# A change to a kernel

A Trainium2 kernel in raw Bass. Each change is traced through the code before it is run; then its result is given, and at the end why.

## The inputs

From the reference program:

~~~python
D_MODEL = 1024
BATCH = 1
SEQ = 1024
DEPTH = 1
BRANCH_WIDTH = D_MODEL // 2
HEAD_DIM = 64
N_BRANCH = 4
CONV_WIDTH_A = BRANCH_WIDTH
CONV_K = 3
NSA_HEADS = BRANCH_WIDTH // HEAD_DIM
NSA_KV_GROUPS = 2
NSA_REP = NSA_HEADS // NSA_KV_GROUPS
NSA_WIDTH = NSA_HEADS * HEAD_DIM
KV_WIDTH = NSA_KV_GROUPS * HEAD_DIM
CMP_BLOCK = 32
CMP_STRIDE = 16
SLC_BLOCK = 64
SLC_TOPN = 16
WIN = 512
Q_BLOCK = 128
NEG = -1e30
FORCE = 1e6
POOL_WINDOWS = (2, 4, 8, 16)
POOL_GROUPS = len(POOL_WINDOWS)
POOL_GROUP_DIM = BRANCH_WIDTH // POOL_GROUPS
POOL_WIDTH = BRANCH_WIDTH
SGU_CHUNK = 128
SGU_GROUPS = 4
SGU_WIDTH = BRANCH_WIDTH
SGU_GROUP_DIM = SGU_WIDTH // SGU_GROUPS
D_FF = 2816
FF_CONV_K = 3
RMS_EPS = 1e-6
IN_SPLITS = (CONV_WIDTH_A, CONV_WIDTH_A, CONV_WIDTH_A, NSA_WIDTH, 6 * KV_WIDTH, 3 * NSA_HEADS,
             POOL_WIDTH, 2 * SGU_WIDTH, N_BRANCH * D_MODEL)
N_IN = sum(IN_SPLITS)
kernel_name = 'hybrid_gated_parallel_mixer'
_drawn_inputs = setup_inputs
def setup_inputs(seed: int = 0) -> dict:
    key = jax.random.key(seed)
    k = jax.random.split(key, 20)
    f32 = jnp.float32
    nrm = lambda kk, shape: jax.random.normal(kk, shape, f32)
    L = DEPTH
    return {
        'x': nrm(k[0], (BATCH, SEQ, D_MODEL)),
        'norm1_g': 1.0 + 0.1 * nrm(k[1], (L, D_MODEL)),
        'w_in': nrm(k[2], (L, D_MODEL, N_IN)) * D_MODEL ** -0.5,
        'conv_a_w': nrm(k[3], (L, CONV_K, CONV_WIDTH_A)) * CONV_K ** -0.5,
        'qk_norm_g': 1.0 + 0.1 * nrm(k[4], (L, 4, HEAD_DIM)),
        'cmp_pe': 0.5 * nrm(k[5], (L, 2, CMP_BLOCK, HEAD_DIM)),
        'cmp_w1': nrm(k[6], (L, 2, CMP_BLOCK * HEAD_DIM, HEAD_DIM)) * (CMP_BLOCK * HEAD_DIM) ** -0.5,
        'cmp_w2': nrm(k[7], (L, 2, HEAD_DIM, HEAD_DIM)) * HEAD_DIM ** -0.5,
        'pool_w': nrm(k[8], (L, POOL_GROUPS, POOL_GROUP_DIM, POOL_GROUP_DIM)) * POOL_GROUP_DIM ** -0.5,
        'pool_scale': 1.0 + 0.1 * nrm(k[9], (L, POOL_WIDTH)),
        'sgu_norm_g': 1.0 + 0.1 * nrm(k[10], (L, SGU_WIDTH)),
        'sgu_w': nrm(k[11], (L, SGU_GROUPS, SGU_CHUNK, SGU_CHUNK)) * SGU_CHUNK ** -0.5,
        'sgu_b': 1.0 + 0.1 * nrm(k[12], (L, SGU_GROUPS, SGU_CHUNK)),
        'w_branch': nrm(k[13], (L, N_BRANCH, BRANCH_WIDTH, D_MODEL)) * BRANCH_WIDTH ** -0.5,
        'w_o': nrm(k[14], (L, D_MODEL, D_MODEL)) * D_MODEL ** -0.5,
        'norm2_g': 1.0 + 0.1 * nrm(k[15], (L, D_MODEL)),
        'w_up': nrm(k[16], (L, D_MODEL, 2 * D_FF)) * D_MODEL ** -0.5,
        'conv_ff_w': nrm(k[17], (L, FF_CONV_K, D_FF)) * FF_CONV_K ** -0.5,
        'w_down': nrm(k[18], (L, D_FF, D_MODEL)) * D_FF ** -0.5,
    }
def setup_inputs(seed=0):
    import zlib
    import numpy as np
    out = dict(_drawn_inputs(seed))
    spreads = {}
    factors = {'qk_norm_g': 8.0, 'sgu_norm_g': 2.76}
    for name, (base, spread) in spreads.items():
        noise = np.random.default_rng([zlib.crc32(name.encode()), seed]).standard_normal(out[name].shape)
        drawn = base * np.exp(spread * noise) if base else spread * noise
        out[name] = __import__('jax').numpy.asarray(drawn.astype(out[name].dtype))
    for name, factor in factors.items():
        out[name] = (out[name] * factor).astype(out[name].dtype)
    return out
~~~

## The kernel

This version passes the check below. Parts that the changes do not touch are left out, as marked.

~~~python
from contextlib import ExitStack
import numpy as np
import concourse.bass as bass
from concourse import mybir
ALU = mybir.AluOpType
ACT = mybir.ActivationFunctionType
F32 = mybir.dt.float32
F32R = mybir.dt.float32r
BF16 = mybir.dt.bfloat16
AX = mybir.AxisListType.X
P = 128
S = 1024
DM = 1024
BW = 512
HD = 64
GROUPS = 2
REP = 4
CMP_STRIDE = 16
CMP_BLOCK = 32
WIN = 512
D_FF = 2816
EPS = 1e-6
NEG = -1e30
POOL_WINDOWS = (2, 4, 8, 16)
TT = S // P
KT = DM // P
BK = BW // P
FT = D_FF // P
HALF = 512
NCMP = (S - CMP_BLOCK) // CMP_STRIDE + 1
CW = NCMP + 1
L16 = CMP_BLOCK // 2
KV = GROUPS * HD
COL_Q = 3 * BW
COL_KV = COL_Q + BW
COL_GATE = COL_KV + 6 * KV
COL_POOL = COL_GATE + 3 * GROUPS * REP
COL_SGU = COL_POOL + BW
COL_MERGE = COL_SGU + 2 * BW
QW = REP * HD
GW = 3 * REP
PW = QW + 6 * HD + GW
SPLITS = 7
SPLIT_ORDER = (6, 0, 2, 3, 1, 4, 5)
POOL_SPLITS = (4, 5)
SPLIT_DMAS = {c: 2 if 2 <= c < 6 else 1 for c in SPLIT_ORDER}
CHAIN_TURN = 8 * TT + 11 + 2 * 3 * TT + 1
C_CA = 0
C_CF = C_CA + 3 * BK
C_PS = C_CF + 3 * FT
CHAN = C_PS + BK
DMA_SCRATCH = 2048
SBUF_BASE = 16512
SBUF_LOW = (DMA_SCRATCH - 16384) / 1024
KB = 1024
DIRECT = 2
SEVENS = FT - DIRECT
NB = 4
class Chain:
    def __init__(self, eng, sem):
        self.eng, self.sem, self.n, self.base, self.at = eng, sem, 0, 0, 0
    def enter(self, i, per_turn):
        self.base, self.at, self.per_turn = i * per_turn, self.n, per_turn
    def leave(self, turns):
        assert self.n - self.at == self.per_turn, (self.n - self.at, self.per_turn)
        self.n, self.base = self.at + turns * self.per_turn, 0
    def mark(self, ins):
        ins.then_inc(self.sem, 1)
        self.n += 1
    def wait(self):
        self.eng.wait_ge(self.sem, self.base + self.n)
    def link(self, ins):
        self.mark(ins)
        self.wait()
STAGES = (("merge1", 16, 16), ("conv", 12, 12), ("merge0", 16, 16), ("v", 4, 0), ("pool", 4, 4), ("merge2", 16, 16),
          ("u", 4, 4), ("merge3", 16, 16), ("wo", 8, 0), ("ff", 0, 0))
PIECE = {name: sum(n for _, n, _ in STAGES[:i]) for i, (name, _, _) in enumerate(STAGES)}
CHUNK = {name: sum(n for _, _, n in STAGES[:i]) for i, (name, _, _) in enumerate(STAGES)}
def after(eng, semaphore, base, n):
    if n > 0:
        eng.wait_ge(semaphore, base + n)
TILE_ORDER = list(range(TT - 1, -1, -1))
COMPRESS = (3, 6, 10)
def attention_tasks():
    tasks = []
    for i in TILE_ORDER:
        first = max(0, i - WIN // P)
        tasks.append((i, "slc", 0, (i + 1) * P, i + 1))
        tasks.append((i, "win", first * P, (i + 1 - first) * P, i + 1 - first))
        tasks.append((i, "cmp", 0, CW, 1))
    return tasks
def attention_pieces(keys):
    pieces = []
    for c in range(0, keys, HALF):
        w = min(HALF, keys - c)
        heads = min(REP, HALF // w)
        heads = REP if heads == REP else 2 if heads >= 2 else 1
        pieces += [(r, heads, c, w) for r in range(0, REP, heads)]
    return pieces
LAG = 3
LEAD = 12
RING = 4
MAXIMA = 4
def attention_slots(tasks):
    units = [(n, j) for n, t in enumerate(tasks) for j in range(t[4])]
    pieces = [(n,) + p for n, t in enumerate(tasks) for p in attention_pieces(t[3])]
    first_unit = [units.index((n, 0)) for n in range(len(tasks))]
    last_unit = [first_unit[n] + tasks[n][4] - 1 for n in range(len(tasks))]
    slots, at = [], 0
    for u in range(len(units) + LAG + 4):
        slot = dict(n=u, pieces=[], unit=None, values=None, turn=None, sum=None, final=None, evacuate=None)
        ahead = units[min(u, len(units) - 1)][0] + MAXIMA - 1
        while at < len(pieces) and pieces[at][0] <= ahead and (tasks[pieces[at][0]][1] != "cmp" or u > COMPRESS[2]) and (
                first_unit[pieces[at][0]] <= u + 3 or at <= u + LEAD and len(slot["pieces"]) < 2):
            slot["pieces"].append((at,) + pieces[at])
            at += 1
        if u < len(units):
            slot["unit"] = (u,) + units[u]
        if LAG <= u < len(units) + LAG:
            slot["values"] = (u - LAG,) + units[u - LAG]
        for n, last in enumerate(last_unit):
            if last + LAG == u:
                slot["evacuate"] = n
            if last + LAG + 1 == u:
                slot["turn"] = n
            if last + LAG + 2 == u and n % 3 == 2:
                slot["sum"] = n // 3
            if last + LAG + 3 == u and n % 3 == 2:
                slot["final"] = n // 3
        slots.append(slot)
    assert at == len(pieces)
    return slots, last_unit, len(units), len(pieces)
def build(nc, x, norm1_g, w_in, conv_a_w, qk_norm_g, cmp_pe, cmp_w1, cmp_w2, pool_w, pool_scale,
          sgu_norm_g, sgu_w, sgu_b, w_branch, w_o, norm2_g, w_up, conv_ff_w, w_down, out):
    tasks = attention_tasks()
    slots, last_unit, UNITS, PIECES = attention_slots(tasks)
    NT = len(tasks)
    piece_end = [0] * NT
    for slot in slots:
        for at, n, *_ in slot["pieces"]:
            piece_end[n] = at + 1
    wide = [n for n, t in enumerate(tasks) if t[3] > HALF]
    both_at, BOTH = {n: k for k, n in enumerate(wide)}, len(wide)
    BRANCH = {"cmp": 0, "slc": 1, "win": 2}
    with ExitStack() as ctx:
        def place(name, at_kb, shape, dt):
            return nc.alloc_sbuf_tensor_at(name, shape, dt, offset=SBUF_BASE + int(at_kb * KB))
        def sem(name):
            return ctx.enter_context(nc.semaphore(name))
        actT_h = place("actT_h", 0, [P, KT, S], F32R)
        actT_l = place("actT_l", 32, [P, KT, S], F32R)
        outb_h = place("outb_h", 64, [P, BK, S], F32R)
        outb_l = place("outb_l", 80, [P, BK, S], F32R)
        x_in = place("x_in", 64, [P, TT, DM], F32)
        w1 = place("w1", 72, [P, 2, L16, HD], F32)
        kcT = place("kcT", 88, [P, 2, S], F32)
        raw = place("raw", 96, [P, 2, 1024], F32)
        kv_raw = place("kv_raw", 190, [P, 4, 12 * HD], F32)
        wp_h = place("wp_h", 104, [P, KT, PW], F32R)
        wp_l = place("wp_l", 104 + KT * PW * 4 / KB, [P, KT, PW], F32R)
        pT = place("pT", 104, [P, RING, HALF], F32)
        pT_h = place("pT_h", 112, [P, RING, HALF], F32R)
        pT_l = place("pT_l", 120, [P, RING, HALF], F32R)
        shift = place("shift", 128, [P, MAXIMA, REP, P], F32R)
        oT = place("oT", 136, [HD + 1, 2, HALF], F32)
        o_gated = place("o_gated", 140.5, [P, 4, REP * HD], F32)
        qT = place("qT", 146, [P, REP, S], F32R)
        kAB = place("kAB", 162, [P, 4, S], F32R)
        v_h = place("v_h", 178, [P, 2, TT, HD + 1], F32R)
        v_l = place("v_l", 182.0625, [P, 2, TT, HD + 1], F32R)
        xn = place("xn", 146, [P, 2, DM], F32)
        norm1_b = place("norm1_b", 154, [P, DM], F32)
        squares = place("squares", 162, [P, DM], F32)
# ... lines 174 to 235 left out
        def small(name, shape, dt=F32):
            n = int(np.prod(shape[1:])) * (2 if dt == BF16 else 4)
            t = place(name, cur[0], shape, dt)
            cur[0] += -(-n // 32) * 32 / KB
            assert cur[0] <= 207.8, cur[0]
            return t
        ident = small("ident", [P, P])
        identb = small("identb", [P, P], BF16)
        tri = small("tri", [P, P], BF16)
# ... lines 245 to 270 left out
        bank = ctx.enter_context(nc.psum_tensor("bank", [P, 8, HALF], F32))
# ... lines 272 to 320 left out
        gated = sem("gated")
        summed = sem("summed")
        pool_chain = sem("pool_chain")
        final_done = sem("final_done")
        oh_done = sem("oh_done")
        ol_done = sem("ol_done")
        piece_loaded = [sem("piece_loaded0"), sem("piece_loaded1")]
        ph_done = sem("ph_done")
# ... lines 329 to 394 left out
        def wp_piece(t, c):
            if c < 2:
                return t[:, 4 * c:4 * c + 4, 0:QW]
            if c < 6:
                return t[:, 2 * (c - 2):2 * (c - 2) + 2, QW:QW + 6 * HD]
            return t[:, :, QW + 6 * HD:PW]
        def raw_piece(c):
            if c < 2:
                return raw[:, c, 0:4 * QW].rearrange("p (k n) -> p k n", k=4)
            if c < 6:
                return kv_raw[:, c - 2, :].rearrange("p (k n) -> p k n", k=2)
            return graw[:, :, :]
        def wo_low(k):
            return wo_l0[:, k, :] if k < 2 else wo_l2[:, k - 2, :]
        def turned_tile(first_bank, t):
            b = first_bank + 2 * (t % 2)
            return bank[:, b:b + 2, :].rearrange("p b (k n) -> p (b k) n", n=P)
        MIXED = ((), (0, 1, 2, 3), (4, 5, 6, 7), ())
# ... lines 413 to 415 left out
        def corner(a, k0, half):
            return a[:, k0:k0 + 4, half * HALF:(half + 1) * HALF]
        b11, b12, b21, b22 = ((corner(actT_h, 4 * i, j), corner(actT_l, 4 * i, j)) for i in range(2) for j in range(2))
        t1, t2, t3, t4 = ((h[:, :, :], l[:, :, :]) for h, l in ((t1_h, t1_l), (t2_h, t2_l), (t3_h, t3_l), (t4_h, t4_l)))
        def first_op(u):
            return u * 4 if isinstance(u, int) and u <= DIRECT else u * 7 - DIRECT * 3
        def tap(u, j):
            at = u + (C_CF + j * FT)
            return chan[:, at:at + 1] if isinstance(u, int) else chan[:, bass.ds(at, 1)]
        block = ctx.enter_context(nc.Block())
        @block.sync
        def _(sp):
# ... lines 428 to 440 left out
            for g in range(GROUPS):
                if g:
                    sp.wait_ge(wpl_done, g * (SPLITS - len(POOL_SPLITS)))
                    sp.wait_ge(wpl_pool, g * len(POOL_SPLITS))
                for c in SPLIT_ORDER:
                    if c < 2:
# ... lines 447 to 459 left out
                if g == 0:
                    sp.wait_ge(xn_done, 4)
                    for j in range(2):
                        for half in range(2):
                            rows = cmp_w1[0, j, half * L16 * HD:(half + 1) * L16 * HD, :]
                            sp.dma_start(w1[half * HD:(half + 1) * HD, j, :, :],
                                          rows.rearrange("(l d) e -> d l e", d=HD)).then_inc(w1_loaded, 16)
            sp.wait_ge(wpl_done, GROUPS * (SPLITS - len(POOL_SPLITS)))
            def load(m, slot, dst, src):
                sp.wait_ge(pl_done, m + 1)
                sp.sem_inc(passed, 1)
                sp.dma_start(dst, src).then_inc(piece_loaded[slot], 16)
            def ring_piece(slot, k=KT):
                return raw[:, slot, 0:k * P].rearrange("p (k n) -> p k n", k=k)
            def load_merge(b, turn, m0):
                g0 = [sp_value((turn * 2 + a) * P + (COL_MERGE + b * DM)) for a in range(2)]
                y0 = [sp_value((turn * 2 + a) * P) for a in range(2)]
                wb = w_branch[0, b].rearrange("(k p) n -> p k n", p=P)
                for a in range(2):
                    load(turn * 4 + (m0 + 2 * a), 0, ring_piece(0), w_in_k[:, :, bass.ds(g0[a], P)])
                    load(turn * 4 + (m0 + 2 * a + 1), 1, ring_piece(1, BK), wb[:, :, bass.ds(y0[a], P)])
            def sp_value(v):
                return v if isinstance(v, int) else sp.snap(v)
# ... lines 483 to 517 left out
            def up_columns(u):
                for i, col in enumerate((u * P, u * P + D_FF)):
                    at = bass.ds(sp_value(col), P)
                    sp.dma_start(ring_piece(i), w_up_k[:, :, at]).then_inc(fw_loaded, 16)
            def down_rows(u):
                at = bass.ds(sp_value(u * (P * DM)), P * DM)
                sp.dma_start(wd_raw[:, :], w_down_flat[at].rearrange("(p n) -> p n", p=P)).then_inc(wd_loaded, 16)
# ... lines 525 to 547 left out
        def _(pool):
            nc.gpsimd.memset(ident[:, :], 0.0).then_inc(consts_made, 1)
            nc.gpsimd.memset(tri[:, :], 0.0).then_inc(consts_made, 1)
            nc.gpsimd.memset(wstart[:, :], 0.0).then_inc(consts_made, 1)
# ... lines 552 to 566 left out
            pool.wait_ge(consts_made, 11)
            nc.gpsimd.tensor_copy(identb[:, :], ident[:, :]).then_inc(consts_made, 1)
            with pool.Fori(0, GROUPS) as g:
                for m, c in enumerate(POOL_SPLITS):
# ... lines 571 to 573 left out
                for m, c in enumerate(POOL_SPLITS):
                    pool.wait_ge(wph_pool, g * len(POOL_SPLITS) + m + 1)
                    nc.gpsimd.tensor_tensor(wp_piece(wp_l, c), raw_piece(c), wp_piece(wp_h, c).bitcast(F32),
                                            ALU.subtract).then_inc(wpl_pool, 1)
                for slot in slots:
# ... lines 579 to 589 left out
                    if slot["sum"] is not None:
# ... lines 591 to 594 left out
                        pool.wait_ge(pool_chain, g * TT + i + 1)
                        nc.gpsimd.tensor_tensor(o[0], o[0], o[2], ALU.add).then_inc(summed, 1)
                pool.wait_ge(ol_done, g * TT + TT)
            pool.wait_ge(v_mm, TT)
            nc.gpsimd.iota(pool_t16[:, :], pattern=[[1, 16]], base=1, channel_multiplier=0,
# ... lines 600 to 603 left out
            def whole(out_, b, k):
                return nc.gpsimd.tensor_tensor(out_, b[0][:, k, :].bitcast(F32), b[1][:, k, :].bitcast(F32), ALU.add)
            def minus(out_, a, b):
                return nc.gpsimd.tensor_tensor(out_, a, b, ALU.subtract)
# ... lines 608 to 640 left out
        def _(act):
            def input_squares(t):
                act.wait_ge(x_loaded[t], 16)
                if t:
                    act.wait_ge(sq_done, t)
                nc.scalar.activation(squares[:, :], x_in[:, t, :], ACT.Square,
                        accum_out=ssq[:, t:t + 1]).then_inc(sq_done, 1)
# ... lines 648 to 660 left out
            with act.Fori(0, GROUPS) as g:
# ... lines 662 to 665 left out
                def evacuate_transposes(t):
                    act.wait_ge(qkT_done, g * TT + t + 1)
                    nc.scalar.activation(qT[:, :, t * P:(t + 1) * P],
                                         bank[:, 4, :].rearrange("p (r n) -> p r n", r=REP), ACT.Copy)
                    kc = bank[:, 6, 0:2 * P].rearrange("p (j n) -> p j n", j=2)
                    nc.scalar.activation(kcT[0:HD, :, t * P:(t + 1) * P], kc[0:HD, :, :], ACT.Copy)
                    lo = CMP_STRIDE if t == 0 else 0
                    nc.scalar.activation(kcT[HD:P, :, t * P + lo - CMP_STRIDE:(t + 1) * P - CMP_STRIDE],
                                         kc[HD:P, :, lo:P], ACT.Copy).then_inc(evq_done, 1)
# ... lines 675 to 714 left out
                for slot in slots:
# ... lines 716 to 731 left out
                    if slot["final"] is not None:
                        i = slot["final"]
                        act.wait_ge(final_done, g * TT + i + 1)
                        q0 = TILE_ORDER[i] * P
                        nc.scalar.activation(outb_h[:, bass.ds(g * 2, 2), q0:q0 + P],
# ... lines 737 to 739 left out
            def high(m, slot, dst, src):
                act.wait_ge(piece_loaded[slot], (m // 2) * 16 + 16 if isinstance(m, int) else m)
                nc.scalar.activation(dst, src, ACT.Copy).then_inc(ph_done, 1)
            def high_ring(turn, per, m, c, slot):
                act.wait_ge(piece_loaded[slot], turn * (per // 2 * 16) + (m // 2 * 16 + 16))
                act.wait_ge(mm_done, turn * per + (c + 1))
                nc.scalar.activation(ring_h[:, slot, :], raw[:, slot, :], ACT.Copy).then_inc(ph_done, 1)
            def merge(b, turn, m0, c0, t0, last=False, beside=None, beside_at=0):
                sig = sig_0 if b == 0 else sig_all
                for a in range(2):
# ... lines 750 to 776 left out
            def value_weights():
                for c in range(4):
                    high(PIECE["v"] + c, c % 2, wv_h[:, 2 * c:2 * c + 2, :],
                            raw[:, c % 2, :].rearrange("p (k n) -> p k n", k=2))
# ... lines 781 to 791 left out
            def pool_out(q):
                act.wait_ge(pooly_mm, q + 1)
                nc.scalar.activation(outb_h[:, q, :], flat[:, (2 + q % 2) * 1024:(3 + q % 2) * 1024], ACT.Copy,
                                     scale=chan[:, C_PS + q:C_PS + q + 1]).then_inc(obh_done, 1)
# ... lines 796 to 812 left out
            def gate_out(q):
                act.wait_ge(mix_done, q + 1)
                nc.scalar.activation(outb_h[:, q, :], sgu_u[:, q, :], ACT.Copy).then_inc(obh_done, 1)
# ... lines 816 to 861 left out
            def sum_of_squares(t):
                act.wait_ge(x2_done, t + 1)
                if t:
                    act.wait_ge(sq_done, TT + t)
                nc.scalar.activation(squares2[:, :], x2[:, t, :], ACT.Square, accum_out=ssq[:, t:t + 1]).then_inc(sq_done, 1)
            def root(t0, t1, count):
                act.wait_ge(xa_done, TT + count)
                nc.scalar.activation(x2a[:, 1, t0:t1], x2a[:, 0, t0:t1], ACT.Sqrt).then_inc(xr_done, 1)
# ... lines 870 to 879 left out
            def first_tap(u, half, ready):
                act.wait_ge(*ready)
                if not (isinstance(u, int) and u == 0):
                    act.wait_ge(ffl_done, u * 2 + (half - 1))
                nc.scalar.activation(ffc[:, half * HALF:(half + 1) * HALF], bank[:, half, :], ACT.Copy,
                                     scale=tap(u, 2)).then_inc(tap_done, 1)
            def silu(u, half):
                act.wait_ge(conv_done, u * 4 + (2 * half + 2))
                o_ = ffc[:, half * HALF:(half + 1) * HALF]
                nc.scalar.activation(o_, o_, ACT.Silu).then_inc(silu_done, 1)
            def high_ff(u, half):
                act.wait_ge(gated_up, u * 2 + (half + 1))
                if not (isinstance(u, int) and u == 0):
                    act.wait_ge(d_mm, u * TT + (4 * half + 4 - TT))
                cols = slice(half * HALF, (half + 1) * HALF)
                nc.scalar.activation(ffa_h[:, cols], ffc[:, cols], ACT.Copy).then_inc(ffh_done, 1)
            def high_down(u):
                act.wait_ge(wd_loaded, u * 16 + 16)
                if not (isinstance(u, int) and u == 0):
                    act.wait_ge(d_mm, u * TT)
                else:
                    act.wait_ge(xT_done, 2 * TT)
                nc.scalar.activation(wd_h[:, :], wd_raw[:, :], ACT.Copy).then_inc(wdh_done, 1)
            def last_bank(u, done):
                act.wait_ge(f_mm, done)
                if not (isinstance(u, int) and u == 0):
                    act.wait_ge(gated_up, u * 2)
                nc.scalar.activation(ffd[:, :], bank[:, 3, :], ACT.Copy).then_inc(fe_done, 1)
            def high_t(k):
                for i, (at, t_, s_) in enumerate(((1, t1, 0), (3, t3, 1), (4, t2, 2), (6, t4, 1))):
                    act.wait_ge(tdiff_done, 6 * k + at)
                    nc.scalar.activation(t_[0][:, k, :], side[s_][:, :], ACT.Copy).then_inc(th_done, 1)
# ... lines 912 to 936 left out
            high_down(1)
            def seven(u, last=False):
                n = first_op(u)
                high_block(u, 2)
# ... lines 941 to 969 left out
        def _(dve):
            ch = Chain(dve, dve_chain)
            def inverse_root(a, root, y, t, n, root_done, count):
                dve.wait_ge(root_done, count)
                ch.link(nc.vector.reciprocal(y, root))
                ch.link(nc.vector.tensor_tensor(t, y, y, ALU.mult))
                ch.link(nc.vector.tensor_tensor(t, t, a, ALU.mult))
                ch.link(nc.vector.tensor_scalar(t, t, -0.5, 1.5, ALU.mult, ALU.add))
                ch.link(nc.vector.tensor_tensor(y, y, t, ALU.mult))
# ... lines 979 to 1016 left out
            with dve.Fori(0, GROUPS) as g:
                ch.enter(g, CHAIN_TURN)
                for m, c in enumerate([c for c in SPLIT_ORDER if c not in POOL_SPLITS]):
                    dve.wait_ge(wph_done, g * (SPLITS - len(POOL_SPLITS)) + m + 1)
                    nc.vector.tensor_tensor(wp_piece(wp_l, c), raw_piece(c), wp_piece(wp_h, c).bitcast(F32),
                                            ALU.subtract).then_inc(wpl_done, 1)
# ... lines 1023 to 1087 left out
                def low_part(u, n, j):
                    dve.wait_ge(pth_done, g * UNITS + u + 1)
                    nr = CW if tasks[n][1] == "cmp" else P
                    nc.vector.tensor_tensor(pT_l[0:nr, u % RING, :], pT[0:nr, u % RING, :],
                                            pT_h[0:nr, u % RING, :].bitcast(F32), ALU.subtract).then_inc(ptl_done, 1)
                last = None
                for slot in slots:
# ... lines 1095 to 1110 left out
                    if slot["turn"] is not None:
# ... lines 1112 to 1120 left out
                        if n >= 4:
                            dve.wait_ge(final_done, g * TT + (n - 4) // 3 + 1)
                        nc.vector.tensor_tensor(o_gated[:, n % 4, :].rearrange("p (r d) -> p r d", r=REP), o[:, :, 0:HD],
                                                wgt[:, :].unsqueeze(2).broadcast_to([P, REP,
                                                        HD]), ALU.mult).then_inc(gated, 1)
                    if slot["final"] is not None:
# ... lines 1127 to 1130 left out
                        nc.vector.tensor_tensor(o[1], bank[:, 2, 0:2 * P].rearrange("p (b n) -> p b n", b=2),
                                                o[0].bitcast(F32), ALU.subtract).then_inc(ol_done, 1)
                ch.leave(GROUPS)
            def low(turn, per, m, dst, src, hi):
                dve.wait_ge(ph_done, turn * per + (m + 1))
                nc.vector.tensor_tensor(dst, src, hi.bitcast(F32), ALU.subtract).then_inc(pl_done, 1)
            def low_ring(turn, m, slot):
                low(turn, 4, m, ring_l[:, slot, :], raw[:, slot, :], ring_h[:, slot, :])
            def merge(b, turn, m0, c0, t0, last=False, beside=None, beside_at=0):
                sig = sig_0 if b == 0 else sig_all
                for a in range(2):
# ... lines 1142 to 1157 left out
            def own(semaphore, value):
                dve.wait_ge(semaphore, value)
# ... lines 1160 to 1163 left out
            for c in range(3 * BK):
# ... lines 1165 to 1169 left out
                if c % 3 == 1:
# ... lines 1171 to 1178 left out
                    if q >= 2:
                        dve.wait_ge(obl_done, q - 1)
                    ch.link(nc.vector.tensor_scalar(o_, u_[:, 0:S], taps[0], None, ALU.mult))
                    ch.link(nc.vector.scalar_tensor_tensor(o_, u_[:, 1:S + 1], taps[1], o_, ALU.mult, ALU.add))
                    ch.link(nc.vector.scalar_tensor_tensor(o_, u_[:, 2:S + 2], taps[2], o_, ALU.mult, ALU.add))
# ... lines 1184 to 1189 left out
            def value_weights():
                for c in range(4):
                    low(0, 4, PIECE["v"] + c, wv_l[:, 2 * c:2 * c + 2, :],
                            raw[:, c % 2, :].rearrange("p (k n) -> p k n", k=2),
                        wv_h[:, 2 * c:2 * c + 2, :])
# ... lines 1195 to 1207 left out
            for q, w in enumerate(POOL_WINDOWS):
                ch.link(nc.vector.tensor_scalar(pool_inv[:, q, :], pool_t16[:, :], float(w), None, ALU.min))
            ch.link(nc.vector.reciprocal(pool_inv[:, :, :], pool_inv[:, :, :]))
            ch.link(nc.vector.memset(pool_p[:, :, 0:16], 0.0))
            ch.link(nc.vector.memset(pool_s[:, :, 0:16], 0.0))
            def pool_low(q):
                dve.wait_ge(obh_done, BK + q + 1)
                nc.vector.scalar_tensor_tensor(outb_l[:, q, :], flat[:, (2 + q % 2) * 1024:(3 + q % 2) * 1024],
                                               chan[:, C_PS + q:C_PS + q + 1], outb_h[:, q, :].bitcast(F32),
                                               ALU.mult, ALU.subtract).then_inc(obl_done, 1)
# ... lines 1218 to 1244 left out
            def gate_product(q):
                o = sgu_u[:, q, :].rearrange("p (t n) -> p t n", t=TT)
                dve.wait_ge(u_done, q + 1)
                nc.vector.tensor_tensor(o, o, sgu_m[:, :, q, :], ALU.mult).then_inc(mix_done, 1)
            def gate_low(q):
                own(mix_done, q + 1)
                dve.wait_ge(obh_done, 2 * BK + q + 1)
                nc.vector.tensor_tensor(outb_l[:, q, :], sgu_u[:, q, :], outb_h[:, q, :].bitcast(F32),
                        ALU.subtract).then_inc(obl_done, 1)
# ... lines 1254 to 1280 left out
            def merged_low(k):
                own(acc_done, 2 + 3 * KT + k + 1)
                dve.wait_ge(mgh_done, k + 1)
                nc.vector.tensor_tensor(actT_l[:, k, :], merged[:, k, :], actT_h[:, k, :].bitcast(F32),
                        ALU.subtract).then_inc(mgl_done, 1)
                low(0, 4, PIECE["wo"] + k, wo_low(k), raw[:, k % 2, :], wo_h[:, k, :])
            def first_merged():
                merged_low(0)
                merged_low(1)
            merge(3, KT // 2 - 1, PIECE["merge3"], CHUNK["merge3"], 3 * KT, last=True, beside=first_merged, beside_at=1)
            for k in range(2, KT):
                merged_low(k)
            def low_block(u, o):
                n = first_op(u) + o
                sevens = not (isinstance(u, int) and u < DIRECT)
                dve.wait_ge(fh_done, n + 1)
                src = operand_of[o] if sevens else raw_block[o]
                nc.vector.tensor_tensor(block_l[:, o % 4, :], src, block_h[:, o % 4, :].bitcast(F32),
                                        ALU.subtract).then_inc(fl_done, 1)
            for o in range(4):
                low_block(0, o)
            def normed(t):
                if t >= 2:
                    dve.wait_ge(xT_done, TT + t - 1)
                nc.vector.scalar_tensor_tensor(xn2[:, t % 2, :], x2[:, t, :], x2a[:, 2, t:t + 1], norm2_b[:, :],
                                               ALU.mult, ALU.mult).then_inc(xn_done, 1)
            def residual(t):
                dve.wait_ge(x_loaded[t], 32)
                dve.wait_ge(wo_mm, t + 1)
                b = 2 * (t % 4) if t < 4 else 2 * (t % 2)
                nc.vector.tensor_tensor(x2[:, t, :], x2[:, t, :], flat[:, b * HALF:(b + 2) * HALF],
                        ALU.add).then_inc(x2_done, 1)
            def second_norm(t0, t1, count):
                dve.wait_ge(sq_done, TT + t1)
                nc.vector.tensor_scalar(x2a[:, 0, t0:t1], ssq[:, t0:t1], 1.0 / DM, EPS, ALU.mult,
                        ALU.add).then_inc(xa_done, 1)
                inverse_root(x2a[:, 0, t0:t1], x2a[:, 1, t0:t1], x2a[:, 2, t0:t1], x2a[:, 3, t0:t1], t1 - t0, xr_done,
                        TT + count)
# ... lines 1319 to 1335 left out
            def other_taps(u, half):
                dve.wait_ge(tap_done, u * 2 + (half + 1))
                at = half * HALF
                for i, back in enumerate((1, 2)):
                    lo = at if half else back
                    if i:
                        dve.wait_ge(conv_done, u * 4 + (2 * half + 1))
                    nc.vector.scalar_tensor_tensor(ffc[:, lo:at + HALF], flat[:, lo - back:at + HALF - back], tap(u, 2 - back),
                                                   ffc[:, lo:at + HALF], ALU.mult, ALU.add).then_inc(conv_done, 1)
            def times_up(u, half, ready):
                dve.wait_ge(silu_done, u * 2 + (half + 1))
                dve.wait_ge(*ready)
                o_ = ffc[:, half * HALF:(half + 1) * HALF]
                nc.vector.tensor_tensor(o_, o_, ffd[:, :] if half else bank[:, 2, :], ALU.mult).then_inc(gated_up, 1)
            def low_ff(u, half):
                dve.wait_ge(ffh_done, u * 2 + (half + 1))
                cols = slice(half * HALF, (half + 1) * HALF)
                nc.vector.tensor_tensor(ffa_l[:, cols], ffc[:, cols], ffa_h[:, cols].bitcast(F32),
                                        ALU.subtract).then_inc(ffl_done, 1)
            def low_down(u):
                dve.wait_ge(wdh_done, u + 1)
                nc.vector.tensor_tensor(wd_l[:, :], wd_raw[:, :], wd_h[:, :].bitcast(F32), ALU.subtract).then_inc(wdl_done, 1)
            def add_down(u, *tiles):
                for t in tiles:
                    dve.wait_ge(d_mm, u * TT + (t + 1))
                    nc.vector.tensor_tensor(x2[:, t, :], x2[:, t, :], flat[:, (2 + t % 2) * 1024:(3 + t % 2) * 1024],
                                            ALU.add).then_inc(d_done, 1)
            def whole(k):
                if k:
                    dve.wait_ge(tdiff_done, 6 * k)
                for b, s_ in ((b11, side[0]), (b12, side[1])):
                    nc.vector.tensor_tensor(s_[:, :], b[0][:, k, :].bitcast(F32), b[1][:, k, :].bitcast(F32),
                                            ALU.add).then_inc(whole_done, 1)
            def low_t(k):
                for i, (t_, s_) in enumerate(((t1, 0), (t3, 1), (t2, 2), (t4, 1))):
                    dve.wait_ge(th_done, 4 * k + i + 1)
                    nc.vector.tensor_tensor(t_[1][:, k, :], side[s_][:, :], t_[0][:, k, :].bitcast(F32),
                                            ALU.subtract).then_inc(tl_done, 1)
# ... lines 1374 to 1409 left out
            low_down(1)
            def seven(u, last=False):
                n = first_op(u)
                first = isinstance(u, int) and u == DIRECT
                low_block(u, 2)
                if not first:
                    other_taps(u - 1, 1)
                low_block(u, 3)
                if not first:
                    times_up(u - 1, 1, (other_done, u - DIRECT))
                low_block(u, 4)
                if not first:
                    low_ff(u - 1, 1)
                low_block(u, 5)
# ... lines 1424 to 1432 left out
                nc.vector.tensor_tensor(ffd[:, :], ffd[:, :], bank[:, 1, :], ALU.add).then_inc(other_done, 1)
                if not last:
                    low_block(u + 1, 0)
                add_down(u - 1, 5)
                times_up(u, 0, (f_mm, n + 6))
                if not last:
                    low_block(u + 1, 1)
                add_down(u - 1, 6)
# ... lines 1441 to 1444 left out
            with dve.Fori(DIRECT + 1, FT - 1) as u:
                seven(u)
            seven(FT - 1, last=True)
            add_down(FT - 1, 0)
            other_taps(FT - 1, 1)
# ... lines 1450 to 1455 left out
        def _(pe):
            pe.wait_ge(consts_made, 12)
            for t in range(TT):
                if t == TT - 2:
                    pe.wait_ge(const_loaded, 16 * 5)
                    nc.tensor.transpose(bank[:, 6, 0:CHAN], chan_rows[:, :], ident[0:CHAN, 0:CHAN])
                    nc.tensor.transpose(bank[:, 6, CHAN:CHAN + 2 * L16], pe_rows[:, :],
                            ident[0:2 * L16, 0:2 * L16]).then_inc(chan_turned, 1)
                pe.wait_ge(xn_done, t + 1)
                if t >= 2:
                    pe.wait_ge(xl_done, t - 1)
                for k in range(KT):
                    ins = nc.tensor.transpose(bank[:, 2 * (t % 2) + k // 4, (k % 4) * P:(k % 4 + 1) * P],
                                              xn[:, t % 2, k * P:(k + 1) * P], ident[:, :])
                ins.then_inc(xT_done, 1)
            pe.wait_ge(xl_done, TT)
            pe.wait_ge(chan_done, 1)
            with pe.Fori(0, GROUPS) as g:
                def transposes(t):
                    pe.wait_ge(qkl_done, g * TT + t + 1)
                    after(pe, evq_done, g * TT, t)
                    after(pe, evk_done, g * TT, t)
                    for m in range(10):
                        ins = nc.tensor.transpose(bank[:, 4 + m // 4, (m % 4) * P:(m % 4 + 1) * P],
                                                  dup[:, t % 2, m, :], ident[:, :])
                    ins.then_inc(qkT_done, 1)
                for t in range(TT):
                    pe.wait_ge(xl_done, t + 1)
                    after(pe, pcopy_done, g * TT, t - 1)
                    A, B = bank[:, 2 * (t % 2), 0:QW], bank[:, 2 * (t % 2) + 1, 0:PW - QW]
                    for k in range(KT):
                        if t == 0 and k in (0, 2, 4):
                            pe.wait_ge(wpl_done, g * (SPLITS - len(POOL_SPLITS)) + {0: 3, 2: 4, 4: 5}[k])
                        if t == 0 and k in (4, 6):
                            pe.wait_ge(wpl_pool, g * len(POOL_SPLITS) + {4: 1, 6: 2}[k])
                        xh, xl = (a[:, k, t * P:(t + 1) * P] for a in (actT_h, actT_l))
                        first, last = k == 0, k == KT - 1
                        nc.tensor.matmul(A, xh, wp_h[:, k, 0:QW], start=first, stop=False)
                        nc.tensor.matmul(B, xh, wp_h[:, k, QW:PW], start=first, stop=False)
                        nc.tensor.matmul(A, xh, wp_l[:, k, 0:QW], start=False, stop=False)
                        nc.tensor.matmul(B, xh, wp_l[:, k, QW:PW], start=False, stop=False)
                        nc.tensor.matmul(A, xl, wp_h[:, k, 0:QW], start=False, stop=last)
                        ins = nc.tensor.matmul(B, xl, wp_h[:, k, QW:PW], start=False, stop=last)
                    ins.then_inc(proj_done, 1)
                    if t >= 1:
# ... lines 1501 to 1507 left out
                transposes(TT - 1)
                def compressed(step, part=None):
                    if step == 0:
                        if part == 0:
# ... lines 1512 to 1524 left out
                    else:
                        pe.wait_ge(compress_dve, g * 3 + 3)
                        pe.sem_inc(passed, 1)
                        for a in range(2):
                            ins = nc.tensor.transpose(bank[:, 7, 384 + a * CW:384 + a * CW + NCMP],
                                                      ckd[0:NCMP, a, :, :].rearrange("n u d -> n (u d)"), ident[0:NCMP,
                                                              0:NCMP])
                    if part is None or part == 3:
                        ins.then_inc(compress_pe, 1)
                def rows(at, n, r0, heads, c, w):
                    i, kind, k0, keys, blocks = tasks[n]
                    after(pe, max_done, g * PIECES, at - 1)
                    masks = []
                    if kind == "cmp":
# ... lines 1539 to 1544 left out
                    for r in range(heads):
                        o = bank[:, at % 2, r * w:(r + 1) * w]
                        kh = kcAB[:, 0, :] if kind == "cmp" else kAB[:, 2 * (kind == "win"), k0 + c:k0 + c + w]
                        ins = nc.tensor.matmul(o, qT[:, r0 + r, i * P:(i + 1) * P], kh, start=True, stop=not masks)
                        for m, (a, mw, mask) in enumerate(masks):
                            ins = nc.tensor.matmul(o[:, a:a + mw], identb[:, :], mask, start=False, stop=m == len(masks) - 1)
                    ins.then_inc(rows_done, 1)
                def scores(u, n, j):
                    i, kind, k0, keys, blocks = tasks[n]
                    if j == 0:
                        pe.wait_ge(shift_done, g * NT + n + 1)
                    after(pe, exp_done, g * UNITS, u - 1)
                    q = qT[:, :, i * P:(i + 1) * P]
                    if kind == "cmp":
                        pe.sem_inc(passed, 1)
                        nr, kh, kl, mask = CW, kcAB[:, 0, :], kcAB[:, 1, :], cmask[:, i, :]
                    else:
                        nr, at = P, k0 + j * P
                        kh, kl = (kAB[:, 2 * (kind == "win") + a, at:at + P] for a in range(2))
                        mask = tri[:, :] if j == blocks - 1 else None
                        if kind == "win" and i >= WIN // P and j == 0:
                            mask = wstart[:, :]
                    o = bank[0:nr, 3 + u % 2, :]
                    nc.tensor.matmul(o, kh, q, start=True, stop=False)
                    nc.tensor.matmul(o, kl, q, start=False, stop=False)
                    if mask is not None:
                        nc.tensor.matmul(o, mask, identb[:, :].unsqueeze(1).broadcast_to([P, REP, P]), start=False,
                                stop=False)
                    nc.tensor.matmul(o, ones[:, 0:nr], shift[:, n % MAXIMA, :, :], start=False,
                            stop=True).then_inc(s_done, 1)
                def values(u, n, j):
                    i, kind, k0, keys, blocks = tasks[n]
                    pe.wait_ge(ptl_done, g * UNITS + u + 1)
                    if j == 0:
                        after(pe, evac_done, g * NT, n - 1)
                    pe.sem_inc(passed, 1)
                    if kind == "cmp":
                        nr, vh, vl = CW, vc_h[:, :], vc_l[:, :]
                    else:
                        ty = 0 if kind == "slc" else 1
                        nr, vh, vl = P, v_h[:, ty, k0 // P + j, :], v_l[:, ty, k0 // P + j, :]
                    o = bank[0:HD + 1, 5 + n % 2, :]
                    nc.tensor.matmul(o, vh, pT_h[0:nr, u % RING, :], start=j == 0, stop=False)
                    nc.tensor.matmul(o, vh, pT_l[0:nr, u % RING, :], start=False, stop=False)
                    nc.tensor.matmul(o, vl, pT_h[0:nr, u % RING, :], start=False, stop=j == blocks - 1).then_inc(pv_done, 1)
                pe.wait_ge(compress_dve, g * 3 + 1)
                pe.wait_ge(evq_done, g * TT + TT)
                pe.wait_ge(evk_done, g * TT + TT)
                for slot in slots:
                    if slot["n"] <= COMPRESS[0]:
                        compressed(0, slot["n"])
                    elif slot["n"] in COMPRESS:
                        compressed(COMPRESS.index(slot["n"]))
                    if slot["n"] == COMPRESS[2] + 1:
                        pe.wait_ge(compress_act, g * 3 + 3)
                    for piece in slot["pieces"]:
                        rows(*piece)
                    if slot["unit"]:
                        scores(*slot["unit"])
                    if slot["values"]:
                        values(*slot["values"])
                    if slot["turn"] is not None:
                        n = slot["turn"]
                        pe.wait_ge(evac_done, g * NT + n + 1)
                        after(pe, gated, g * NT, n)
                        pe.sem_inc(passed, 1)
                        for r in range(REP):
                            ins = nc.tensor.transpose(bank[:, 7, r * (HD + 1):(r + 1) * (HD + 1)],
                                                      oT[:, n % 2, r * P:(r + 1) * P], ident[0:HD + 1, 0:HD + 1])
                        ins.then_inc(turned, 1)
                    if slot["final"] is not None:
                        i = slot["final"]
                        pe.wait_ge(summed, g * TT + i + 1)
                        after(pe, ol_done, g * TT, i)
                        for b in range(2):
                            ins = nc.tensor.transpose(bank[:, 2, b * P:(b + 1) * P],
                                                      o_gated[:, 3 * i % 4, b * P:(b + 1) * P], ident[:, :])
                        ins.then_inc(final_done, 1)
                pe.wait_ge(exp_done, g * UNITS + UNITS)
                pe.wait_ge(ol_done, g * TT + TT)
            def product(k_tiles, wh, wl, ah, al, out_bank, normed_tiles=False):
                for h in range(2):
                    if normed_tiles:
                        pe.wait_ge(xl_done, TT + 4 * (h + 1))
                    cols = slice(h * HALF, (h + 1) * HALF)
                    for k in range(k_tiles):
                        if normed_tiles and (h, k) in ((0, 2), (0, 5), (0, 7)):
                            turn_normed(TT - 3 + (2, 5, 7).index(k))
                        o = bank[:, out_bank + h, :]
                        nc.tensor.matmul(o, wh(k), ah[:, k, cols], start=k == 0, stop=False)
                        nc.tensor.matmul(o, wh(k), al[:, k, cols], start=False, stop=False)
                        ins = nc.tensor.matmul(o, wl(k), ah[:, k, cols], start=False, stop=k == k_tiles - 1)
                return ins
            def chunk(turn, m, c, slot, k_tiles, ah, al, tile, normed_tiles=False):
                pe.wait_ge(pl_done, turn * 4 + (2 + m + 1))
                pe.wait_ge(freed, turn * 4 + (c + 1))
                product(k_tiles, lambda k: ring_h[:, slot, k * P:(k + 1) * P], lambda k: ring_l[:, slot, k * P:(k + 1) * P],
                        ah, al, 2 * tile, normed_tiles).then_inc(mm_done, 1)
            def merge(turn, m0, c0, branch_ready, beside=None):
                for a in range(2):
                    chunk(turn, m0 + 2 * a, c0 + 2 * a, 0, KT, actT_h, actT_l, 2 * a)
                    if beside and a == 0:
                        beside()
                    if branch_ready:
                        pe.wait_ge(obl_done, branch_ready)
                    chunk(turn, m0 + 2 * a + 1, c0 + 2 * a + 1, 1, BK, outb_h, outb_l, 2 * a + 1)
            pe.sem_inc(mm_done, 2)
            with pe.Fori(0, KT // 2) as t:
                merge(t, PIECE["merge1"], CHUNK["merge1"], 0)
            for c in range(3 * BK):
                chunk(0, PIECE["conv"] + c, CHUNK["conv"] + c, c % 2, KT, actT_h, actT_l, (CHUNK["conv"] + c) % 4)
            with pe.Fori(0, KT // 2) as t:
                merge(t, PIECE["merge0"], CHUNK["merge0"], BK)
            def pool_product(q):
                pe.wait_ge(poolw_l, 1)
                pe.wait_ge(pooldl_done, q + 1)
                if q < 2:
                    pe.wait_ge(gelu_done, TT)
                else:
                    pe.wait_ge(obl_done, BK + q - 1)
                for h in range(2):
                    cols = slice(h * HALF, (h + 1) * HALF)
                    o = bank[:, 2 * (2 + q % 2) + h, :]
# ... lines 1668 to 1692 left out
            for q in range(BK):
# ... lines 1694 to 1696 left out
                if q == 0:
                    pe.wait_ge(sguw_masked, 1)
                    pe.wait_ge(freed, 4 + CHUNK["u"])
                    for g4 in range(BK):
                        ins = nc.tensor.transpose(bank[:, 4, g4 * P:(g4 + 1) * P], sgu_w32[:, g4, :], ident[:, :])
                    ins.then_inc(swT_done, 1)
                for t in MIXED[q]:
# ... lines 1704 to 1718 left out
            def output_products(t, k, first_bank):
                mh, ml = (a[:, k, t * P:(t + 1) * P] for a in (actT_h, actT_l))
                for n, (m, w) in enumerate(((mh, wo_h[:, k, :]), (mh, wo_low(k)), (ml, wo_h[:, k, :]))):
                    for h in range(2):
                        ins = nc.tensor.matmul(bank[:, first_bank + h, :], m, w[:, h * HALF:(h + 1) * HALF],
                                               start=k == 0 and n == 0, stop=k == KT - 1 and n == 2)
                if k == KT - 1:
                    ins.then_inc(wo_mm, 1)
# ... lines 1727 to 1733 left out
            def turn_normed(t):
                pe.wait_ge(xn_done, TT + t + 1)
                if t < 2:
                    pe.wait_ge(x2_done, t + 3)
                else:
                    pe.wait_ge(xl_done, TT + t - 1)
                for k in range(KT):
                    ins = nc.tensor.transpose(bank[:, 4 + 2 * (t % 2) + k // 4, (k % 4) * P:(k % 4 + 1) * P],
                                              xn2[:, t % 2, k * P:(k + 1) * P], ident[:, :])
                ins.then_inc(xT_done, 1)
            for t in range(TT - 3):
# ... lines 1745 to 1749 left out
            def down(u, *tiles):
                for t in tiles:
                    if t == 0:
                        pe.wait_ge(wdl_done, u + 1)
                    if t % 4 == 0:
                        pe.wait_ge(ffl_done, u * 2 + (t // 4 + 1))
                    if not (isinstance(u, int) and u == 0 and t < 2):
                        pe.wait_ge(d_done, u * TT + (t + 1))
                    o = [bank[:, 4 + 2 * (t % 2) + h, :] for h in range(2)]
# ... lines 1759 to 1763 left out
            def block_product(out_bank, slot, b, start, stop, seeded=False):
                o = bank[:, out_bank, :]
                for k in range(4):
                    wh, wl = (a[:, slot, k * P:(k + 1) * P] for a in (block_h, block_l))
                    nc.tensor.matmul(o, wh, b[0][:, k, :], start=start and k == 0, stop=False, skip_group_check=seeded)
                    nc.tensor.matmul(o, wh, b[1][:, k, :], start=False, stop=False, skip_group_check=seeded)
                    ins = nc.tensor.matmul(o, wl, b[0][:, k, :], start=False, stop=stop and k == 3, skip_group_check=seeded)
                return ins
# ... lines 1772 to 1803 left out
                def operand(o):
                    pe.wait_ge(fl_done, n + (o + 1))
# ... lines 1806 to 1834 left out
_INS = ["x", "norm1_g", "w_in", "conv_a_w", "qk_norm_g", "cmp_pe", "cmp_w1", "cmp_w2", "pool_w", "pool_scale",
        "sgu_norm_g", "sgu_w", "sgu_b", "w_branch", "w_o", "norm2_g", "w_up", "conv_ff_w", "w_down"]
def kernel(**inputs):
    import concourse.bacc as bacc
    from concourse.bass_utils import run_bass_kernel_spmd as run
    nc = bacc.Bacc("TRN2", target_bir_lowering=False, num_devices=1, dynamic_dma_scratch_size=DMA_SCRATCH)
    arrays, args = {}, []
    for name in _INS:
        a = np.ascontiguousarray(inputs[name])
        arrays[f"in_{name}"] = a
        args.append(nc.dram_tensor(f"in_{name}", a.shape, mybir.dt.from_np(a.dtype), kind="ExternalInput").ap())
    args.append(nc.dram_tensor("out_0", (1, S, DM), F32, kind="ExternalOutput").ap())
    build(nc, *args)
    return run(nc, [arrays], core_ids=[0]).results[0]["out_0"]
~~~

## The check

Each version is built for the chip and then run in the instruction-level simulator with its race detector on. The run must end, and the outputs must be finite and agree with the reference within bounds. A version can fail by a data race, a semaphore race, a deadlock, NaN or inf, wrong values, a read of memory that it has not written, or a refusal by the build. The simulator fills memory that was never written with NaN and refuses most reads of bytes that still belong to an earlier tile.

## Change 1, to the kernel above

~~~diff
--- before.py
+++ after.py
@@ -107,7 +107,7 @@
     first_unit = [units.index((n, 0)) for n in range(len(tasks))]
     last_unit = [first_unit[n] + tasks[n][4] - 1 for n in range(len(tasks))]
     slots, at = [], 0
-    for u in range(len(units) + LAG + 4):
+    for u in range(len(units) + LAG + 5):
         slot = dict(n=u, pieces=[], unit=None, values=None, turn=None, sum=None, final=None, evacuate=None)
         ahead = units[min(u, len(units) - 1)][0] + MAXIMA - 1
         while at < len(pieces) and pieces[at][0] <= ahead and (tasks[pieces[at][0]][1] != "cmp" or u > COMPRESS[2]) and (
@@ -125,7 +125,8 @@
                 slot["turn"] = n
             if last + LAG + 2 == u and n % 3 == 2:
                 slot["sum"] = n // 3
-            if last + LAG + 3 == u and n % 3 == 2:
+            late = 4 if n + 4 <= len(tasks) - 3 else 3
+            if last + LAG + late == u and n % 3 == 2:
                 slot["final"] = n // 3
         slots.append(slot)
     assert at == len(pieces)
@@ -1603,6 +1604,14 @@
                         scores(*slot["unit"])
                     if slot["values"]:
                         values(*slot["values"])
+                    if slot["final"] is not None:
+                        i = slot["final"]
+                        pe.wait_ge(summed, g * TT + i + 1)
+                        after(pe, ol_done, g * TT, i)
+                        for b in range(2):
+                            ins = nc.tensor.transpose(bank[:, 2, b * P:(b + 1) * P],
+                                                      o_gated[:, 3 * i % 4, b * P:(b + 1) * P], ident[:, :])
+                        ins.then_inc(final_done, 1)
                     if slot["turn"] is not None:
                         n = slot["turn"]
                         pe.wait_ge(evac_done, g * NT + n + 1)
@@ -1612,14 +1621,6 @@
                             ins = nc.tensor.transpose(bank[:, 7, r * (HD + 1):(r + 1) * (HD + 1)],
                                                       oT[:, n % 2, r * P:(r + 1) * P], ident[0:HD + 1, 0:HD + 1])
                         ins.then_inc(turned, 1)
-                    if slot["final"] is not None:
-                        i = slot["final"]
-                        pe.wait_ge(summed, g * TT + i + 1)
-                        after(pe, ol_done, g * TT, i)
-                        for b in range(2):
-                            ins = nc.tensor.transpose(bank[:, 2, b * P:(b + 1) * P],
-                                                      o_gated[:, 3 * i % 4, b * P:(b + 1) * P], ident[:, :])
-                        ins.then_inc(final_done, 1)
                 pe.wait_ge(exp_done, g * UNITS + UNITS)
                 pe.wait_ge(ol_done, g * TT + TT)
             def product(k_tiles, wh, wl, ah, al, out_bank, normed_tiles=False):
~~~

### Trace

1. The hunks.
- Hunk 1: the slot loop runs one trip longer, `LAG + 5`; one more slot in `slots`.
- Hunk 2: `slot["final"]` moves to `last + LAG + late`, with `late` 4 or 3. This moves the final blocks on PE, ACT and DVE (`summed`, `final_done`, `ol_done`, bank 2, `o_gated`).
- Hunks 3 and 4: on PE the final block goes ahead of the turn block within a slot, unchanged inside.

2. Numbers. There are 24 tasks, n = 3i (slc), 3i+1 (win), 3i+2 (cmp), for tiles 7 down to 0. Blocks per tile (slc, win, cmp): (8,5,1), (7,5,1), (6,5,1), (5,5,1), (4,4,1), (3,3,1), (2,2,1), (1,1,1). The total is 36+30+8 = 74 units.
last_unit: 7,12,13 | 20,25,26 | 32,37,38 | 43,48,49 | 53,57,58 | 61,64,65 | 67,69,70 | 71,72,73.
`late` is 4 when n + 4 <= 21, so for n = 2..17 (i = 0..5); it is 3 for n = 20 and 23.
Turn slot = last+4, sum slot = last+5.
Final slots: 20, 33, 45, 56, 65, 72 (late, last+7), then 76, 79 (last+6). They are ascending and distinct, so the `final_done` and `ol_done` counts i+1 keep their order.

3. The extra slot. u runs to 74+3+5-1 = 81. Slots 80 and 81 hold no unit (u < 74), no values (u < 77), no turn (last is 77), no final (last is 79). Pieces were all placed earlier, as the same assert held on the shorter loop. No instruction is added, so `ch.leave` counts stay at `CHAIN_TURN`.

4. Can DVE wait on a final that PE has not yet issued? The DVE turn has `dve.wait_ge(final_done, g * TT + (n - 4) // 3 + 1)` for n >= 4. Final i is thus first needed by n = 3i+4; n = 3i+3 needs only final i-1.
- i=0: final 20, turn(4) at 25+4 = 29.
- i=3: final 56, turn(13) at 61.
- i=4: final 65, turn(16) at 68.
- i=5: final 72, turn(19) at 73.
- i=6: final 76, turn(22) at 72+4 = 76, the same slot.
- i=7: final 79, no later turn.

In slot 76 PE issues final 6, then turn 22. Final 6 needs `summed` >= 7, from the Pool sum at slot 75 over tasks 18..20 (turns 71, 73, 74), and `ol_done` >= 6, from DVE slot 72. All of these lie in earlier slots, so DVE turn 22 gets `final_done` 7. Had i=6 been late (slot 77), PE turn 23 would not precede it either, but the `late` condition leaves it at 76 anyway.

5. Slots with a late final and a turn together. turn(15) is at 61+4 = 65 with final 4. PE issues final 4 (`summed` 5 from slot 63, `ol_done` 4 from slot 56), then turn 15 (`gated` >= 15, DVE turn 14 at slot 62). DVE does turn 15, needing `final_done` (11//3)+1 = 4, then its final, needing PE final 4, already issued. No cycle forms. For i=5, turn(18) at 71 now precedes final 5 at 72; it needs `final_done` 5, given at slot 65.

6. Does `o_gated` get overwritten before the later read? Final i reads `o_gated[:, 3 * i % 4, ...]`. The next DVE write to that slot is n = 3i+4, held by the `final_done` wait of step 4, which is attached to the last transpose. The Trainium skill, "PSUM — Partial Sum Buffer", states that matmuls start and complete in program order, so that increment covers both transposes. Turn 3i+3 writes slot (3i+3)%4, a different one: for i=5, slot 2 against 3. The writer of the read bytes is the Pool add, covered by `pe.wait_ge(summed, ...)`.

7. Bank 2. PE writes final i after `after(pe, ol_done, g * TT, i)`; ACT reads after `final_done` i+1. The printed attention code uses banks 0/1, 3/4, 5/6 and 7 otherwise, so the shift meets no other bank-2 user. The waits before the DVE subtract and parts of compressed and rows are left out. For g=1, i=0, `pe.wait_ge(ol_done, g * TT + TT)` at the end of the previous trip guards the bank.

8. New neighbours on PE. Every wait travelled with its block. In slot 76 turn 22 now follows final 6; it keeps `evac_done` and `after(pe, gated, g * NT, n)` for bank 7 and `oT`. The later ACT and DVE finals wait on earlier PE work. The Pool sum lines are partly left out; slot 75's sum needs only `gated` 21, reached at slot 74.

9. Weighing. No cycle, count change or unguarded access was found. The riskiest access is the delayed read of `o_gated` against the write by task 3i+4, closed by `dve.wait_ge(final_done, g * TT + (n - 4) // 3 + 1)`; the tightest ordering is slot 76, closed by final preceding turn on PE. The version should pass.

Verdict before the run: it passes the check (chance of passing: 88 in 100).

### Result

The version passed the check. It also gave the right result on a Trainium2 chip.

## Why change 1 passed

A near version deadlocked:

~~~text
DeadlockException: Deadlock detected!
simulate(): machine quiescent with 8 timeline(s) still parked — deadlock:
  Core 0: DVE waits for PE, PE waits for DVE.
  The program has branches, so an instruction said to be still to come may never run.
  Core 0: DVE is stuck at I-4548 (TensorTensor, kernel.py:1123): final_done (Sem164) is 6 and must be >= 7. PE I-6905 (Matmult, kernel.py:1620) adds 1 on each pass of its loop, and PE is stuck in that loop at I-8072; 7 more instructions would add to it.
[cut]
~~~

From that version to this one:

~~~diff
--- before.py
+++ after.py
@@ -126,5 +126,6 @@
             if last + LAG + 2 == u and n % 3 == 2:
                 slot["sum"] = n // 3
-            if last + LAG + 4 == u and n % 3 == 2:
+            late = 4 if n + 4 <= len(tasks) - 3 else 3
+            if last + LAG + late == u and n % 3 == 2:
                 slot["final"] = n // 3
         slots.append(slot)
@@ -1604,4 +1605,12 @@
                     if slot["values"]:
                         values(*slot["values"])
+                    if slot["final"] is not None:
+                        i = slot["final"]
+                        pe.wait_ge(summed, g * TT + i + 1)
+                        after(pe, ol_done, g * TT, i)
+                        for b in range(2):
+                            ins = nc.tensor.transpose(bank[:, 2, b * P:(b + 1) * P],
+                                                      o_gated[:, 3 * i % 4, b * P:(b + 1) * P], ident[:, :])
+                        ins.then_inc(final_done, 1)
                     if slot["turn"] is not None:
                         n = slot["turn"]
@@ -1613,12 +1622,4 @@
                                                       oT[:, n % 2, r * P:(r + 1) * P], ident[0:HD + 1, 0:HD + 1])
                         ins.then_inc(turned, 1)
-                    if slot["final"] is not None:
-                        i = slot["final"]
-                        pe.wait_ge(summed, g * TT + i + 1)
-                        after(pe, ol_done, g * TT, i)
-                        for b in range(2):
-                            ins = nc.tensor.transpose(bank[:, 2, b * P:(b + 1) * P],
-                                                      o_gated[:, 3 * i % 4, b * P:(b + 1) * P], ident[:, :])
-                        ins.then_inc(final_done, 1)
                 pe.wait_ge(exp_done, g * UNITS + UNITS)
                 pe.wait_ge(ol_done, g * TT + TT)
~~~

The rule comes from the code. DVE's turn of task 3i+4 holds at `dve.wait_ge(final_done, g * TT + (n - 4) // 3 + 1)` until final i, and PE's turn of task 3i+5 holds at `after(pe, gated, g * NT, n)` until that DVE turn. PE must therefore issue final i before turn 3i+5.

The margin is thinnest at i=6. In the near version final 6 sat at 70+3+4 = 77, the slot of turn 23 (73+4), with the turn block first. DVE's turn 22 needed (22-4)//3+1 = 7, matching "final_done (Sem164) is 6 and must be >= 7" at I-4548. PE, stuck at I-8072, was likely waiting for `gated` >= 23 ahead of final 6; the message does not name that wait.

`late = 4 if n + 4 <= len(tasks) - 3 else 3` gives 3 for n=20, so final 6 stays at slot 76, as in the passing kernel. Finals 20, 33, 45, 56, 65, 72, 76 all precede turns 30, 42, 53, 62, 69, 74, 77. Moving the final block ahead of the turn block breaks the same cycle at slot 77; each of the two edits alone is not run.

The trace in hindsight. The forecast was right. Step 4 decided it by placing final 6 at slot 76 with `summed` 7 and `ol_done` 6 from earlier slots. Step 9 is false in "slot 76, closed by final preceding turn on PE": PE's turn 22 needs `gated` >= 22, from DVE turn 21, which needs `final_done` 6 from slot 72, so either order works there. The cycle lies with turn 23 at slot 77. Steps 7 and 8 rested on left-out lines: other bank 2 users, "needs only `gated` 21", and the wait of the DVE final. The pass with the race detector settles these for the check.

To carry over. When a stage of a static slot schedule is delayed, list for every trip, above all the short last ones, the slot of the delayed increment against the first wait on the same engine that depends on it through another engine, including the order inside a shared slot.
